# A change to a kernel

A Trainium2 kernel in Tile for eight cores. Each change is traced through the code before it is run; then its result is given, and at the end why.

## The inputs

From the reference program:

~~~python
D_MODEL = 1024
BATCH = 1
SEQ = 512
DEPTH = 1
N_MEM = 256
GRID_W = 64
EPS = 1e-6
ATT_HEADS = 8
ATT_KV_HEADS = 2
ATT_HEAD_DIM = 64
ATT_Q_DIM = ATT_HEADS * ATT_HEAD_DIM
ATT_KV_DIM = ATT_KV_HEADS * ATT_HEAD_DIM
ATT_BLOCK = 128
ROPE_THETA = 10000.0
ROPE_PAIRS_PER_AXIS = ATT_HEAD_DIM // 4
HG_HEADS = 4
HG_HEAD_K = 128
HG_HEAD_V = 128
HG_KEY_DIM = HG_HEADS * HG_HEAD_K
HG_VAL_DIM = HG_HEADS * HG_HEAD_V
HG_CHUNK = 32
MIX_WIDTH = ATT_Q_DIM + HG_VAL_DIM
IN_SPLITS = (ATT_Q_DIM, ATT_KV_DIM, ATT_KV_DIM, HG_KEY_DIM, HG_KEY_DIM, HG_KEY_DIM, HG_VAL_DIM, HG_VAL_DIM)
N_IN = ATT_Q_DIM + 2 * ATT_KV_DIM + 3 * HG_KEY_DIM + 2 * HG_VAL_DIM
X_HEADS = 4
X_HEAD_DIM = D_MODEL // X_HEADS
D_FF = 2816
CONV_W = 3
kernel_name = "hymba_axial_gqa_hgrn2_sandwich_convffn"
_drawn_inputs = setup_float32
def setup_float32(seed: int = 0) -> dict:
    key = jax.random.key(0)
    ks = jax.random.split(key, 22)
    f32 = jnp.float32
    L = DEPTH
    def nrm(k, shape, scale):
        return jax.random.normal(k, shape, f32) * scale
    def gain(k, shape):
        return 1.0 + nrm(k, shape, 0.05)
    return {
        "x": nrm(ks[0], (BATCH, SEQ, D_MODEL), 1.0),
        "mem": nrm(ks[1], (BATCH, N_MEM, D_MODEL), 1.0),
        "pre_mix_g": gain(ks[2], (L, D_MODEL)),
        "w_in": nrm(ks[3], (L, D_MODEL, N_IN), D_MODEL ** -0.5),
        "q_norm_g": gain(ks[4], (L, ATT_HEAD_DIM)),
        "k_norm_g": gain(ks[5], (L, ATT_HEAD_DIM)),
        "hg_lb": nrm(ks[6], (2, L + 1, HG_KEY_DIM), 0.5),
        "hg_out_norm_g": gain(ks[7], (L, HG_HEAD_V)),
        "w_out": nrm(ks[8], (L, MIX_WIDTH, D_MODEL), MIX_WIDTH ** -0.5),
        "post_mix_g": gain(ks[9], (L, D_MODEL)),
        "pre_x_g": gain(ks[10], (L, D_MODEL)),
        "mem_norm_g": gain(ks[11], (L, D_MODEL)),
        "w_xq": nrm(ks[12], (L, D_MODEL, D_MODEL), D_MODEL ** -0.5),
        "w_xkv": nrm(ks[13], (L, D_MODEL, 2 * D_MODEL), D_MODEL ** -0.5),
        "w_xo": nrm(ks[14], (L, D_MODEL, D_MODEL), D_MODEL ** -0.5),
        "post_x_g": gain(ks[15], (L, D_MODEL)),
        "pre_ffn_g": gain(ks[16], (L, D_MODEL)),
        "w_up": nrm(ks[17], (L, D_MODEL, 2 * D_FF), D_MODEL ** -0.5),
        "conv_w": nrm(ks[18], (L, CONV_W, 2 * D_FF), CONV_W ** -0.5),
        "conv_b": nrm(ks[19], (L, 2 * D_FF), 0.02),
        "w_down": nrm(ks[20], (L, D_FF, D_MODEL), D_FF ** -0.5),
        "post_ffn_g": gain(ks[21], (L, D_MODEL)),
    }
def setup_float32(seed=0):
    import zlib
    import numpy as np
    out = dict(_drawn_inputs(seed))
    spreads = {}
    factors = {'q_norm_g': 8.0, 'k_norm_g': 8.0, 'conv_b': 4.099, 'hg_lb': 2.879}
    for name, (base, spread) in spreads.items():
        noise = np.random.default_rng([zlib.crc32(name.encode()), seed]).standard_normal(out[name].shape)
        drawn = base * np.exp(spread * noise) if base else spread * noise
        out[name] = jnp.asarray(drawn.astype(out[name].dtype))
    for name, factor in factors.items():
        out[name] = (out[name] * factor).astype(out[name].dtype)
    return out
def setup_inputs():
    return {k: jnp.asarray(v).astype(jnp.bfloat16) for k, v in setup_float32(0).items()}
~~~

## The kernel

This version passes the check below.

~~~python
import numpy as np
import ml_dtypes
from concourse import mybir
import concourse.bass as bass
from concourse.kernels.custom_comms.mesh import tile_mesh_allgather_device, tile_mesh_alltoall_device
AF = mybir.ActivationFunctionType
ALU = mybir.AluOpType
AX = mybir.AxisListType
BF = mybir.dt.bfloat16
F32 = mybir.dt.float32
GROUPS = [list(range(8))]
EPS = 1e-6
LEVELS = (256, 128, 64, 32, 16, 8, 4, 2, 1)
def input_shard_spec():
    return {
        "mem": (None, "hbm", None),
        "w_xq": (None, None, ("core_a", "core_b")),
        "w_xo": (None, ("core_a", "core_b"), None),
        "hg_lb": (None, None, ("core_a", "core_b", "hbm")),
    }
def _constants():
    p = np.arange(128)
    ident = np.eye(128, dtype=np.float32)
    rot = np.zeros((128, 128), np.float32)
    for i in range(0, 128, 2):
        rot[i + 1, i] = -1.0
        rot[i, i + 1] = 1.0
    shift = np.zeros((128, 64), np.float32)
    shift[64 + np.arange(64), np.arange(64)] = 1.0
    bd = (p[:, None] // 64 == p[None, :] // 64).astype(np.float32) / 64.0
    pair = (p[:, None] % 64 == p[None, :] % 64).astype(np.float32)
    masks = []
    for b in (8, 4, 2, 1):
        same = p[:, None] // (2 * b) == p[None, :] // (2 * b)
        masks.append((same & (p[:, None] // b != p[None, :] // b)).astype(np.float32))
    masks.append(ident)
    cb = np.concatenate([ident, shift, bd] + masks, axis=1).astype(ml_dtypes.bfloat16)
    t = np.arange(512)
    inv = np.power(np.float32(10000.0), -np.arange(16, dtype=np.float32) / np.float32(16)).astype(np.float32)
    ang = np.concatenate([(t // 64)[:, None].astype(np.float32) * inv, (t % 64)[:, None].astype(np.float32) * inv], axis=1)
    rep = (p % 64) // 2
    cos = np.cos(ang)[:, rep].T.astype(np.float32)
    sin = np.sin(ang)[:, rep].T.astype(np.float32)
    parity = (p[:, None] // 64 == (np.arange(8)[None, :] % 2)).astype(np.float32)
    cf = np.concatenate([rot, pair, cos, sin, ident], axis=1).astype(np.float32)
    return cb, cf, parity
def kernel(tc, ins, outs):
    nc = tc.nc
    sy, ve, sc, gp, te = nc.sync, nc.vector, nc.scalar, nc.gpsimd, nc.tensor
    cb_np, cf_np, par_np = _constants()
    cb_d = nc.inline_tensor(cb_np, name="cb_const")
    cf_d = nc.inline_tensor(cf_np, name="cf_const")
    par_d = nc.inline_tensor(par_np, name="par_const")
    pid = sy.partition_id()
    pid_p = gp.partition_id()
    with tc.sbuf_pool(name="sb", bufs=1) as sb, tc.psum_pool(name="ps", bufs=1) as ps:
        sc.preload_act_table_set("natural_log_exp_and_others")
        def mm(name="mm"):
            return ps.tile([128, 512], F32, name=name, tag="mm", bufs=5)
        def trp(name="tr"):
            return ps.tile([128, 8, 128], BF, name=name, tag="tr", bufs=2)
        xx = sb.tile([128, 2, 4, 1024], BF, name="xx", tag="big16")
        xt, xs = xx[:, 0], xx[:, 1]
        xr = ins["x"][0].rearrange("(i p) d -> p i d", p=128)
        w_in = ins["w_in"][0].rearrange("(k p) n -> p k n", p=128)
        cb = sb.tile([128, cb_np.shape[1]], BF, name="cb")
        galA = sb.tile([8, 128], BF, name="galA")
        sy.dma_start(out=cb[:, 0:128], in_=cb_d[:, 0:128])
        sy.dma_start(out=xt[:, 0, :], in_=xr[:, 0, :])
        sy.dma_start(out=galA[:], in_=ins["pre_mix_g"][0].rearrange("(k p) -> k p", p=128))
        galB = sb.tile([2, 128], BF, name="galB")
        for d in range(2):
            sy.dma_start(out=galB[:, d * 64:d * 64 + 64], in_=ins["hg_lb"][d])
        for i in range(1, 4):
            sy.dma_start(out=xt[:, i, :], in_=xr[:, i, :])
        LR = sb.tile([128, 9, 2, 512], BF, name="LR", tag="LR")
        L, R = {}, {}
        for bi, b in enumerate(LEVELS):
            L[b] = LR[:, bi, 0]
            R[b] = LR[:, bi, 1]
        gall = sb.tile([44, 128], BF, name="gall")
        gp.memset(gall[:], 0.0)
        def after(op, dep, kind=mybir.DependencyClass.NoSync):
            tc.add_manual_dep(op.ins, dep.ins.name, mybir.DependencyInfo(kind, mybir.DependencyReason.DATA))
        def zero_level(bi, dep=None):
            op = gp.memset(LR[:, bi].rearrange("p a t -> p (a t)").bitcast(F32), 0.0)
            if dep is not None:
                after(op, dep)
        gp.dma_start(out=gall[33:34, 0:64], in_=ins["q_norm_g"][0:1, :])
        gp.dma_start(out=gall[33:34, 64:128], in_=ins["k_norm_g"][0:1, :])
        gp.dma_start(out=gall[32:33, :], in_=ins["hg_out_norm_g"][0:1, :])
        for i, nm in ((8, "mem_norm_g"), (16, "pre_x_g"), (36, "pre_ffn_g")):
            gall_op = gp.dma_start(out=gall[i:i + 8, :], in_=ins[nm][0].rearrange("(k p) -> k p", p=128))
        for bi in (8, 0, 1):
            zero_level(bi, gall_op)
        hw = sb.tile([128, 8192], BF, name="hw", tag="hw")
        xT = hw[:, 0:4096].rearrange("p (k t) -> p k t", k=8)
        Wa = hw[:, 4096:5632].rearrange("p (k t) -> p k t", k=8)
        Wv = hw[:, 5632:7168].rearrange("p (k t) -> p k t", k=8)
        Wc = hw[:, 7168:8192].rearrange("p (k t) -> p k t", k=8)
        sy.dma_start(out=Wa[:, :, 0:64], in_=w_in[:, :, bass.ds(pid * 64 + 1280, 64)])
        sy.dma_start(out=Wa[:, :, 64:128], in_=w_in[:, :, bass.ds(pid * 64 + 1792, 64)])
        sy.dma_start(out=Wc[:, :, 0:64], in_=w_in[:, :, bass.ds(pid * 64, 64)])
        sy.dma_start(out=Wc[:, :, 64:128], in_=w_in[:, :, bass.ds((pid // 4) * 64 + 512, 64)])
        sy.dma_start(out=Wa[:, :, 128:192], in_=w_in[:, :, bass.ds(pid * 64 + 768, 64)])
        sy.dma_start(out=Wv[:, :, 0:128], in_=w_in[:, :, bass.ds((pid // 2) * 128 + 2304, 128)])
        sy.dma_start(out=Wv[:, :, 128:192], in_=w_in[:, :, bass.ds((pid // 4) * 64 + 640, 64)])
        sy.dma_start(out=cb[:, 128:], in_=cb_d[:, 128:])
        cf = sb.tile([128, cf_np.shape[1]], F32, name="cf")
        sy.dma_start(out=cf[:], in_=cf_d[:])
        par = sb.tile([128, 1], F32, name="par")
        sy.dma_start(out=par[:], in_=par_d[:, bass.ds(pid, 1)])
        memt = sb.tile([128, 1024], BF, name="memt", tag="tb", bufs=3)
        sy.dma_start(out=memt[:], in_=ins["mem"][0])
        w_xkv = ins["w_xkv"][0].rearrange("(k p) n -> p k n", p=128)
        memw = sb.tile([128, 9216], BF, name="memw", tag="memw")
        wk = memw[:, 0:2048].rearrange("p (k n) -> p k n", k=8)
        wv = memw[:, 2048:4096].rearrange("p (k n) -> p k n", k=8)
        wq = memw[:, 4096:6144].rearrange("p (k n) -> p k n", k=8)
        wo = memw[:, 6144:8192].rearrange("p (k n) -> p k n", k=2)
        sy.dma_start(out=wq, in_=ins["w_xq"][0].rearrange("(k p) n -> p k n", p=128))
        sy.dma_start(out=wk, in_=w_xkv[:, :, bass.ds((pid // 2) * 256, 256)])
        sy.dma_start(out=wv, in_=w_xkv[:, :, bass.ds((pid // 2) * 256 + 1024, 256)])
        sy.dma_start(out=wo, in_=ins["w_xo"][0].rearrange("(k p) n -> p k n", p=128))
        whg = sb.tile([128, 8, 512], BF, name="whg", tag="whg")
        sy.dma_start(out=whg[:], in_=w_in[:, :, 2816:3328])
        wout = sb.tile([128, 8, 1024], BF, name="wout", tag="wout")
        w_out = ins["w_out"][0].rearrange("(k p) n -> p k n", p=128)
        for i in range(4):
            sy.dma_start(out=wout[:, 2 * i:2 * i + 2], in_=w_out[:, 2 * i:2 * i + 2])
        xown = sb.tile([128, 512], BF, name="xown")
        for h in range(2):
            sy.dma_start(out=xown[h * 64:h * 64 + 64, :], in_=ins["x"][0][bass.ds(pid * 64, 64), h * 512:h * 512 + 512])
        gb = sb.tile([128, 3, 512], BF, name="gb")
        for j, nm in enumerate(("post_mix_g", "post_x_g", "post_ffn_g")):
            for h in range(2):
                sy.dma_start(out=gb[h * 64:h * 64 + 64, j, :], in_=ins[nm][0:1, h * 512:h * 512 + 512].partition_broadcast(64))
        ident = cb[:, 0:128]
        shift = cb[:, 128:192]
        bd = cb[:, 192:320]
        masks = [cb[:, 320 + 128 * i:448 + 128 * i] for i in range(5)]
        rot = cf[:, 0:128]
        pair = cf[:, 128:256]
        cos = cf[:, 256:768]
        sin = cf[:, 768:1280]
        identf = cf[:, 1280:1408]
        ones = sb.tile([128, 512], BF, name="ones")
        ve.memset(ones[:], 1.0)
        o128 = sb.tile([128, 128], BF, name="o128")
        ve.memset(o128[:], 1.0 / 128.0)
        mhalf = sb.tile([128, 8], F32, name="mhalf")
        ve.memset(mhalf[:], -0.5)
        epst = sb.tile([128, 1], F32, name="epst")
        ve.memset(epst[:], EPS)
        E1 = sb.tile([128, 512], BF, name="E1")
        ve.memset(E1[:], 1.0)
        def tf(name):
            return sb.tile([128, 512], F32, name=name, tag="tf", bufs=6)
        order = tc.manual_schedule(engines={mybir.EngineType.PE, mybir.EngineType.Activation, mybir.EngineType.DVE})
        order.__enter__()
        ss = sb.tile([128, 4], F32, name="ss")
        mv = sb.tile([128, 4], F32, name="mv")
        rs = sb.tile([128, 4], F32, name="rs")
        rsb = sb.tile([128, 3, 4], BF, name="rsb")
        zp = mm("zp")
        for _ in range(5):
            te.matmul(zp[:], lhsT=ones[:, 0:128], rhs=ones[:], start=True, stop=True, skip_group_check=True)
        gpsA = ps.tile([128, 8], BF, name="gpsA", tag="tr", bufs=2)
        te.transpose(gpsA[:], galA[:], ident[0:8, 0:8])
        gtA = sb.tile([128, 8], F32, name="gtA")
        gtB = sb.tile([128, 8], BF, name="gtB")
        ve.tensor_copy(gtA[:], gpsA[:])
        ve.tensor_copy(gtB[:], gpsA[:])
        gpsB = ps.tile([128, 2], BF, name="gpsB", tag="mm", bufs=5)
        te.transpose(gpsB[:], galB[:], ident[0:2, 0:2])
        gtL = sb.tile([128, 2], F32, name="gtL")
        ve.tensor_copy(gtL[:], gpsB[:])
        lbm = sb.tile([128, 8], F32, name="lbm")
        ve.tensor_tensor(lbm[:, 0:1], gtL[:, 0:1], gtL[:, 1:2], ALU.max)
        ve.tensor_scalar(lbm[:, 1:3], gtL[:, 0:2], lbm[:, 0:1], None, ALU.subtract)
        def sq_x(i):
            junk = sb.tile([128, 1024], BF, name="junk", tag="tb", bufs=3)
            sc.activation(junk[:], xt[:, i, :], AF.Square, accum_out=ss[:, i:i + 1])
        def ev_x(i, tp):
            ve.tensor_copy(xT[:, :, i * 128:i * 128 + 128], tp[:])
        VA = sb.tile([128, 4, 192], BF, name="VA")
        vps = []
        def v_mm(i2):
            vp = mm("vp")
            for i1 in range(2):
                i = i2 * 2 + i1
                for k in range(8):
                    te.matmul(vp[:, i1 * 192:i1 * 192 + 192], lhsT=xT[:, k, i * 128:i * 128 + 128], rhs=Wv[:, k, :], start=k == 0, stop=k == 7)
            vps.append(vp)
        def v_ev(i):
            sc.mul(VA[:, i, :], vps[i // 2][:, (i % 2) * 192:(i % 2) * 192 + 192], rs[:, i:i + 1])
        V = VA[:, :, 0:128]
        AVd = sb.tile([128, 4, 2, 64], BF, name="AVd")
        Es, dfs = {}, {}
        EBIG = (256, 128, 64, 32)
        f, w = slice(0, 64), slice(64, 128)
        def lv_df(b, eng):
            n = 256 // b
            Dv = D[:].rearrange("p (n h b) -> p n h b", h=2, b=b)
            df = tf("df")
            dv = df[:].rearrange("p (n h b) -> p n h b", h=2, b=b)
            ref = Dv[:, :, 1, 0:1].to_broadcast([128, n, b])
            eng.tensor_tensor(dv[:, :, 0, :], ref, Dv[:, :, 0, :], ALU.subtract)
            dfs[b] = df
            return eng.tensor_tensor(dv[:, :, 1, :], Dv[:, :, 1, :], ref, ALU.subtract)
        def lv_exp(b, js=None):
            if b in EBIG:
                E = EE[:, EBIG.index(b)]
            else:
                E = sb.tile([128, 512], BF, name="E", tag="E", bufs=4)
            Es[b] = E
            if b >= 128:
                for j in (range(256 // b) if js is None else js):
                    m = j * 2 * b + b
                    c = m // 128 - 1
                    sc.activation(E[:, m - b:m], D[:, m - b:m], AF.Exp, bias=D[:, m:m + 1], scale=-1.0)
                    sc.activation(E[:, m:m + b], D[:, m:m + b], AF.Exp, bias=nD[:, c:c + 1], scale=1.0)
            else:
                sc.activation(E[:], dfs[b][:], AF.Exp)
        def lv_op(b, which, eng):
            def v(t):
                return t.rearrange("p (n h b) -> p n h b", h=2, b=b)
            E = E1 if b == 1 else Es[b]
            dst, src, part, half = {"Lf": (L, K, f, 0), "Lw": (L, K, w, 1), "Rf": (R, Q, f, 1), "Rw": (R, Q, w, 0)}[which]
            eng.tensor_tensor(v(dst[b])[part, :, half, :], v(E[:])[part, :, half, :], v(src[:])[part, :, half, :], ALU.mult)
        def lv_ops(b, pool=""):
            for which in ("Lf", "Lw", "Rf", "Rw"):
                lv_op(b, which, gp if which in pool.split() else ve)
        ops_ = ps.tile([128, 512], F32, name="ops", tag="acc", bufs=1)
        ams = {}
        send1 = sb.tile([128, 8, 64], BF, name="send1")
        zrow = send1[0:1].rearrange("p r j -> p (r j)")
        ve.memset(zrow, 0.0)
        def gram(b):
            gpz = mm("gpz")
            for i in range(4):
                s0 = i * 128
                te.matmul(gpz[:, s0:s0 + 128], lhsT=(L[b] if b else K)[:, s0:s0 + 128], rhs=(R[b] if b else Q)[:, s0:s0 + 128], start=True, stop=True)
            ams[b] = gpz
        def mask(b):
            Am = sb.tile([128, 4, 128], BF, name="Am", tag="Am", bufs=3)
            bi = (8, 4, 2, 1, 0).index(b)
            ve.tensor_tensor(Am[:], ams[b][:].rearrange("p (i t) -> p i t", i=4), masks[bi].unsqueeze(1).to_broadcast([128, 4, 128]), ALU.mult)
            ams[b] = Am
        def addv(b):
            for i in range(4):
                te.matmul(ops_[:, i * 128:i * 128 + 128], lhsT=V[:, i, :], rhs=ams[b][:, i, :], start=False, stop=False, skip_group_check=True)
        def warm(dst, n):
            for _ in range(n):
                te.matmul(dst[:], lhsT=ones[:, 0:128], rhs=ones[:], start=True, stop=True, skip_group_check=True)
        def fold(out, w, n, k0=0, k1=8):
            ve.tensor_tensor(out, w, gtB[:, k0:k1].unsqueeze(2).to_broadcast([128, k1 - k0, n]), ALU.mult)
        rbp = mm("rbp")
        for i in range(4):
            tp = trp()
            for k in range(8):
                te.transpose(tp[:, k, :], xt[:, i, k * 128:k * 128 + 128], ident)
            warm(zp, 1 if i < 3 else 5)
            sq_x(i)
            ev_x(i, tp)
            if i == 1:
                sc.activation(lbm[:, 3:5], lbm[:, 1:3], AF.Exp)
        fold(Wa[:, 0:2, 0:128], Wa[:, 0:2, 0:128], 128, 0, 2)
        ve.tensor_scalar(mv[:], ss[:], 1.0 / 1024, EPS, ALU.mult, ALU.add)
        sc.activation(rs[:], mv[:], AF.Ln)
        sc.activation(rs[:], rs[:], AF.Exp, scale=-0.5)
        fold(Wa[:, 2:5, 0:128], Wa[:, 2:5, 0:128], 128, 2, 5)
        fold(Wa[:, 5:8, 0:128], Wa[:, 5:8, 0:128], 128, 5, 8)
        ve.tensor_copy(rsb[:, 0, :], rs[:])
        ve.tensor_tensor(rsb[:, 1, :], rs[:], rsb[:, 0, :], ALU.subtract)
        ve.tensor_scalar(rsb[:, 2, :], mv[:], EPS, None, ALU.mult)
        rbc = sb.tile([128, 512], F32, name="rbc")
        Wp = sb.tile([128, 8, 128], F32, name="Wp", tag="A")
        Wh = sb.tile([128, 8, 128], BF, name="Wh")
        Wl = sb.tile([128, 8, 128], BF, name="Wl")
        for hf in range(2):
            h4 = slice(hf * 4, hf * 4 + 4)
            gp.tensor_tensor(Wp[:, h4], Wc[:, h4], gtA[:, h4].unsqueeze(2).to_broadcast([128, 4, 128]), ALU.mult)
        fold(Wh[:], Wc, 128)
        for hf in range(2):
            h4 = slice(hf * 4, hf * 4 + 4)
            wl_op = gp.tensor_tensor(Wl[:, h4], Wp[:, h4], Wh[:, h4], ALU.subtract)
        for bi in (5, 6, 7):
            zero_level(bi, wl_op)
        gps = ps.tile([128, 44], BF, name="gps", tag="tr", bufs=2)
        for k in range(8):
            te.matmul(zp[:], lhsT=Wa[:, k, 0:128], rhs=xT[:, k, :], start=k == 0, stop=k == 7)
            if k == 5:
                for i in range(4):
                    for a in range(2):
                        te.matmul(rbp[:, i * 128:i * 128 + 128], lhsT=rsb[:, a, i:i + 1].to_broadcast([128, 128]), rhs=ident, start=a == 0, stop=a == 1)
        sc.copy(rbc[:], rbp[:])
        cp = mm("cp")
        for k in range(8):
            te.matmul(cp[:], lhsT=Wh[:, k, :], rhs=xT[:, k, :], start=k == 0, stop=False)
        te.transpose(gps[:], gall[:], ident[0:44, 0:44])
        zr = tf("zr")
        ve.tensor_tensor(zr[:], zp[:], rbc[:], ALU.mult)
        ve.tensor_scalar(zr[:], zr[:], -40.0, None, ALU.max)
        ve.tensor_tensor(lbm[:, 5:6], lbm[:, 3:4], lbm[:, 4:5], ALU.add)
        ve.reciprocal(lbm[:, 5:6], lbm[:, 5:6])
        lb = sb.tile([128, 3], F32, name="lb")
        ve.tensor_tensor(lb[:, 0:1], lbm[:, 3:4], lbm[:, 5:6], ALU.mult)
        ve.tensor_tensor(lb[:, 1:2], lbm[:, 4:5], lbm[:, 5:6], ALU.mult)
        ve.tensor_scalar(lb[:, 0:1], lb[:, 0:1], 1e-18, None, ALU.max)
        ve.tensor_scalar(lb[:, 2:3], lb[:, 1:2], -1.0, None, ALU.mult)
        sc.activation(zr[:], zr[:], AF.Exp, scale=-1.0)
        sc.activation(zr[:], zr[:], AF.Ln, bias=1.0)
        gt = sb.tile([128, 44], F32, name="gt")
        fold(Wa[:, :, 128:192], Wa[:, :, 128:192], 64)
        ve.tensor_copy(gt[:], gps[:])
        for k in range(8):
            te.matmul(cp[:], lhsT=Wl[:, k, :], rhs=xT[:, k, :], start=False, stop=k == 7)
        qp = mm("qp")
        def qp_mm(k0, k1):
            for k in range(k0, k1):
                te.matmul(qp[0:64], lhsT=Wa[:, k, 128:192], rhs=xT[:, k, :], start=k == 0, stop=k == 7)
                te.matmul(qp[64:128], lhsT=Wa[:, k, 128:192], rhs=xT[:, k, :], start=k == 0, stop=k == 7)
        qp_mm(0, 4)
        sg = tf("sg")
        sc.activation(sg[:], zr[:], AF.Exp, scale=-1.0)
        X = tf("X")
        ve.memset(X[64:128, 0:1], 0.0)
        sc.activation(X[0:64, :], sg[0:64, :], AF.Ln, bias=lb[0:64, 0:1], scale=lb[0:64, 1:2])
        sc.activation(X[64:128, 1:512], sg[64:128, 0:511], AF.Ln, bias=lb[64:128, 0:1], scale=lb[64:128, 1:2])
        K = sb.tile([128, 512], BF, name="K")
        Q = sb.tile([128, 512], BF, name="Q")
        ve.tensor_scalar(K[:], sg[:], lb[:, 2:3], lb[:, 1:2], ALU.mult, ALU.add)
        fold(Wv[:, 0:4], Wv[:, 0:4], 192, 0, 4)
        cps = tf("cps")
        sc.mul(cps[:], cp[:], gt[:, 33:34])
        csq = sb.tile([128, 512], BF, name="csq", tag="jk", bufs=2)
        sc.activation(csq[:], cp[:], AF.Square)
        rp = mm("rp")
        te.matmul(rp[:], lhsT=rot, rhs=cps[:], start=True, stop=True)
        msp = mm("msp")
        te.matmul(msp[:], lhsT=bd, rhs=csq[:], start=True, stop=False, skip_group_check=True)
        for i in range(4):
            te.matmul(msp[:, i * 128:i * 128 + 128], lhsT=rsb[:, 2, i:i + 1].to_broadcast([128, 128]), rhs=ident, start=False, stop=True, skip_group_check=True)
        qp_mm(4, 8)
        y1 = tf("y1")
        y1_op = gp.tensor_tensor(y1[:], cps[:], cos, ALU.mult)
        D = sb.tile([128, 512], F32, name="D")
        ve.tensor_tensor_scan(D[:], ones[:], X[:], 0.0, ALU.mult, ALU.add)
        nD = sb.tile([128, 3], F32, name="nD")
        ve.tensor_scalar(nD[:], D[:].rearrange("p (a b) -> p a b", b=128)[:, 1:4, 0], -1.0, None, ALU.mult)
        lv_df(8, gp)
        df4_op = lv_df(4, gp)
        EE = sb.tile([128, 4, 512], BF, name="EE", tag="A")
        sc.activation(E1[:].rearrange("p (n h) -> p n h", h=2)[:, :, 0], X[:].rearrange("p (n h) -> p n h", h=2)[:, :, 1], AF.Exp)
        lv_exp(256)
        lv_exp(128, (0,))
        rst = tf("rst")
        sc.activation(rst[:], msp[:], AF.Ln)
        sc.activation(rst[:], rst[:], AF.Exp, scale=-0.5)
        fold(Wv[:, 4:8], Wv[:, 4:8], 192, 4, 8)
        vps = {}
        def v_mm(i):
            if i % 2 == 0:
                vps[i // 2] = mm("vp")
            vp, o = vps[i // 2], (i % 2) * 192
            for k in range(8):
                te.matmul(vp[:, o:o + 192], lhsT=xT[:, k, i * 128:i * 128 + 128], rhs=Wv[:, k, :], start=k == 0, stop=k == 7)
        v_mm(0)
        y2 = tf("y2")
        ve.tensor_tensor(y2[:], rp[:], sin, ALU.mult)
        ve.tensor_tensor(y2[:], y2[:], y1[:], ALU.add)
        lv_op(1, "Lf", ve)
        lv_op(1, "Lw", ve)
        lv_exp(128, (1,))
        y = sb.tile([128, 512], BF, name="y")
        ve.tensor_tensor(y[:], y2[:], rst[:], ALU.mult)
        lv_exp(8)
        kp = mm("kp")
        te.matmul(kp[0:64, :], lhsT=shift, rhs=y[:], start=True, stop=True)
        v_mm(1)
        kT = sb.tile([64, 512], BF, name="kT")
        sc.copy(kT[:], kp[0:64, :])
        qr = tf("qr")
        ve.tensor_tensor(qr[:], qp[:], rbc[:], ALU.mult)
        sq = tf("sq")
        ve.tensor_scalar(sq[:], qr[:], -40.0, None, ALU.max)
        lv_exp(4)
        v_ev(0)
        v_ev(1)
        sc.activation(sq[:], sq[:], AF.Exp, scale=-1.0)
        sc.activation(sq[:], sq[:], AF.Ln, bias=1.0)
        sc.activation(sq[:], sq[:], AF.Exp, scale=-1.0)
        lv_df(2, gp)
        hTo = sb.tile([128, 8, 64], BF, name="hTo")
        ho_op = gp.tensor_tensor(hTo[:], xT[:, :, bass.ds(pid_p * 64, 64)], gtA[:].unsqueeze(2).to_broadcast([128, 8, 64]), ALU.mult)
        after(ho_op, df4_op)
        for bi in (2, 3, 4):
            zero_level(bi, ho_op)
        rbo = sb.tile([128, 64], F32, name="rbo")
        rbo_op = gp.tensor_copy(rbo[:], rbc[:, bass.ds(pid_p * 64, 64)])
        after(rbo_op, df4_op)
        for b in (256, 128):
            lv_op(b, "Lf", ve)
            lv_op(b, "Lw", ve)
        mx = sb.tile([128, 4], F32, name="mx")
        spps = []
        for i in range(4):
            spp = mm("spp")
            te.matmul(spp[:], lhsT=y[0:64, i * 128:i * 128 + 128], rhs=kT[:], start=True, stop=True)
            spps.append(spp)
        v_mm(2)
        v_mm(3)
        wup = sb.tile([128, 8, 2, 352], BF, name="wup", tag="hw")
        w_up = ins["w_up"][0].rearrange("(k p) n -> p k n", p=128)
        for g in range(2):
            sy.dma_start(out=wup[:, :, g, :], in_=w_up[:, :, bass.ds(pid * 352 + g * 2816, 352)])
        cw = sb.tile([4, 2, 352], BF, name="cw")
        for g in range(2):
            sy.dma_start(out=cw[0:3, g, :], in_=ins["conv_w"][0][:, bass.ds(pid * 352 + g * 2816, 352)])
            sy.dma_start(out=cw[3:4, g, :], in_=ins["conv_b"][:, bass.ds(pid * 352 + g * 2816, 352)])
        for i in range(4):
            ve.reduce_max(mx[:, i:i + 1], spps[i][:], axis=AX.X)
        mxb = sb.tile([128, 4], BF, name="mxb")
        ve.tensor_scalar(mxb[:], mx[:], -1.0, None, ALU.mult)
        wqT = xx[:, 1, 2:4].rearrange("p a (k n) -> p a k n", k=8)
        def wq_tr(dc):
            tp = trp()
            for k in range(8):
                te.transpose(tp[:, k, :], wq[:, k, dc * 128:dc * 128 + 128], ident)
            return tp
        lv_df(64, gp)
        lv_df(32, gp)
        lv_df(16, gp)
        v_ev(2)
        v_ev(3)
        lv_exp(2)
        wqp = wq_tr(0)
        mtp = ps.tile([1, 512], BF, name="mtp", tag="mm", bufs=5)
        for i in range(4):
            te.transpose(mtp[0:1, i * 128:i * 128 + 128], mxb[:, i:i + 1], ident)
        nm = sb.tile([1, 512], BF, name="nm")
        ve.tensor_tensor(Q[:], qr[:], sq[:], ALU.mult)
        ve.tensor_copy(nm[:], mtp[:])
        tpm = trp()
        for k in range(8):
            te.transpose(tpm[:, k, :], memt[:, k * 128:k * 128 + 128], ident)
        mT = sb.tile([128, 8, 128], BF, name="mT", tag="tb", bufs=3)
        for d in range(2):
            gp.tensor_copy(AVd[:, :, d, :], VA[:, :, 128:192])
        PT = xx[:, 1, 0:2].rearrange("p a (b t) -> p (a b) t", b=2)
        gram(0)
        sc.copy(wqT[:, 0], wqp[:])
        def st(i):
            stp = mm("stp")
            te.matmul(stp[:], lhsT=kT[:, i * 128:i * 128 + 128], rhs=y[0:64, :], start=True, stop=False)
            te.matmul(stp[:], lhsT=ones[0:1, 0:128], rhs=nm[:], start=False, stop=True)
            sc.activation(PT[:, i, :], stp[:], AF.Exp, scale=0.125)
        def gram_ev(b):
            g_ = sb.tile([128, 4, 128], BF, name="gev", tag="gev", bufs=2)
            sc.copy(g_[:], ams[b][:].rearrange("p (i t) -> p i t", i=4))
            Am = sb.tile([128, 4, 128], BF, name="Am", tag="Am", bufs=3)
            bi = (8, 4, 2, 1, 0).index(b)
            gp.tensor_tensor(Am[:], g_[:], masks[bi].unsqueeze(1).to_broadcast([128, 4, 128]), ALU.mult)
            ams[b] = Am
        lv_op(1, "Rf", ve)
        lv_op(1, "Rw", ve)
        lv_ops(8, pool="Rw")
        gram_ev(0)
        st(0)
        st(1)
        lv_exp(64)
        gram(1)
        st(2)
        st(3)
        lv_ops(4, pool="Rw")
        te.matmul(ops_[:], lhsT=ones[0:1, 0:128], rhs=zrow, start=True, stop=False, skip_group_check=True)
        gram(8)
        lv_ops(2, pool="Rw")
        ve.tensor_tensor(mT[:], tpm[:], gt[:, 8:16].unsqueeze(2).to_broadcast([128, 8, 128]), ALU.mult)
        gram(4)
        gram_ev(1)
        lv_exp(32)
        lv_exp(16)
        lv_ops(64, pool="Rw")
        mask(8)
        den = mm("den")
        for i in range(4):
            te.matmul(den[:], lhsT=ones[:, 0:128], rhs=PT[:, i, :], start=i == 0, stop=i == 3)
        addv(0)
        oa = mm("oa")
        for i in range(4):
            te.matmul(oa[:], lhsT=AVd[:, i], rhs=PT[:, i, :], start=i == 0, stop=i == 3)
        mss = sb.tile([128, 4], F32, name="mss")
        rsmb = sb.tile([128, 2], BF, name="rsmb")
        rden = tf("rden")
        sc.activation(rden[:], den[:], AF.Ln)
        sc.activation(rden[:], rden[:], AF.Exp, scale=-1.0)
        lv_ops(32, pool="Rw")
        for b in (128, 256):
            lv_op(b, "Rf", ve)
            lv_op(b, "Rw", ve)
        mask(4)
        lv_ops(16)
        gram(2)
        wqp = wq_tr(1)
        addv(8)
        kps = mm("kps")
        for dc in range(2):
            for k in range(8):
                te.matmul(kps[:, dc * 128:dc * 128 + 128], lhsT=wk[:, k, dc * 128:dc * 128 + 128], rhs=mT[:, k, :], start=k == 0, stop=k == 7)
        junk = sb.tile([128, 1024], BF, name="junk", tag="tb", bufs=3)
        sc.activation(junk[:], memt[:], AF.Square, accum_out=mss[:, 0:1])
        sc.activation(mss[:, 1:2], mss[:, 0:1], AF.Ln, bias=epst[:], scale=1.0 / 1024)
        sc.activation(mss[:, 2:3], mss[:, 1:2], AF.Exp, scale=-0.5)
        sc.copy(wqT[:, 1], wqp[:])
        sendA = sb.tile([128, 8, 64], BF, name="sendA")
        ve.scalar_tensor_tensor(sendA[:], oa[:].rearrange("p (r j) -> p r j", r=8), par[:], rden[:].rearrange("p (r j) -> p r j", r=8), ALU.mult, ALU.mult)
        recvA = sb.tile([128, 8, 64], BF, name="recvA")
        tile_mesh_alltoall_device(tc, recvA[:], sendA[:], replica_groups=GROUPS, stream="a0")
        mask(2)
        ve.tensor_copy(rsmb[:, 0:1], mss[:, 2:3])
        ve.tensor_tensor(rsmb[:, 1:2], mss[:, 2:3], rsmb[:, 0:1], ALU.subtract)
        addv(1)
        addv(4)
        rmp = ps.tile([128, 128], F32, name="rmp", tag="mm", bufs=5)
        rmb = sb.tile([128, 128], F32, name="rmb")
        KT = sb.tile([128, 2, 128], BF, name="KT")
        gz = sb.tile([128, 256], F32, name="gz")
        sG = sb.tile([128, 8, 128], BF, name="sG")
        GA = sb.tile([128, 8, 8, 128], BF, name="GA")
        HA = sb.tile([128, 8, 1024], BF, name="HA", tag="big16")
        A = sb.tile([128, 4, 512], BF, name="A", tag="A")
        apA = [mm("apA"), mm("apA")]
        apB = []
        for i in range(4):
            ap_, s0 = apA[i // 2], i * 128
            o0 = (i % 2) * 256
            d0 = o0 + (i % 2) * 128
            te.matmul(ap_[:, d0:d0 + 128], lhsT=L[64][:, s0:s0 + 128], rhs=R[64][:, s0:s0 + 128], start=True, stop=False, skip_group_check=True)
            for j in range(2):
                c, o = s0 + j * 64, d0 + j * 64
                te.matmul(ap_[j * 64:j * 64 + 64, o:o + 64], lhsT=L[32][:, c:c + 64], rhs=R[32][:, c:c + 64], start=False, stop=False, skip_group_check=True)
            for j in range(4):
                c, o = s0 + j * 32, d0 + j * 32
                te.matmul(ap_[j * 32:j * 32 + 32, o:o + 32], lhsT=L[16][:, c:c + 32], rhs=R[16][:, c:c + 32], start=False, stop=True, skip_group_check=True)
            if i == 1:
                for a in range(2):
                    te.matmul(rmp[:], lhsT=rsmb[:, a:a + 1].to_broadcast([128, 128]), rhs=ident, start=a == 0, stop=a == 1)
                ve.tensor_copy(rmb[:], rmp[:])
                ve.tensor_tensor(KT[:], kps[:, 0:256].rearrange("p (a n) -> p a n", a=2), rmb[:].unsqueeze(1).to_broadcast([128, 2, 128]), ALU.mult)
        for i in range(4):
            s0, t1 = i * 128, (i ^ 1) * 128
            o1 = (i % 2) * 256 + ((i ^ 1) % 2) * 128
            te.matmul(apA[i // 2][:, o1:o1 + 128], lhsT=L[128][:, s0:s0 + 128], rhs=R[128][:, t1:t1 + 128], start=True, stop=True, skip_group_check=True)
        A2 = A[:].rearrange("p a t -> p (a t)")
        sc.copy(A2[:, 0:512], apA[0][:])
        ve.tensor_copy(A2[:, 512:1024], apA[1][:])
        for a in range(2):
            ap_ = mm("apB")
            t0 = 256 if a == 0 else 0
            for i1 in range(2):
                s0 = (a * 2 + i1) * 128
                te.matmul(ap_[:, i1 * 256:i1 * 256 + 256], lhsT=L[256][:, s0:s0 + 128], rhs=R[256][:, t0:t0 + 256], start=True, stop=True)
            apB.append(ap_)
        sc.copy(A2[:, 1024:1536], apB[0][:])
        ve.tensor_copy(A2[:, 1536:2048], apB[1][:])
        addv(2)
        for hf in range(2):
            gps_ = mm("gps_")
            for k4 in range(4):
                k = hf * 4 + k4
                for dc in range(2):
                    te.matmul(gps_[:, k4 * 128:k4 * 128 + 128], lhsT=wqT[:, dc, k, :], rhs=KT[:, dc, :], start=dc == 0, stop=dc == 1)
            if hf == 0:
                ve.tensor_copy(sG[:, 0:4, :], gps_[:].rearrange("p (k n) -> p k n", k=4))
        for i in range(4):
            t0 = 256 * (i // 2)
            te.matmul(ops_[:, t0:t0 + 256], lhsT=V[:, i, :], rhs=A2[:, i * 256:i * 256 + 256], start=False, stop=False, skip_group_check=True)
        for i in range(4):
            t0 = 256 * (1 - i // 2)
            te.matmul(ops_[:, t0:t0 + 256], lhsT=V[:, i, :], rhs=A2[:, 1024 + i * 256:1280 + i * 256], start=False, stop=True, skip_group_check=True)
        sd_op = sc.copy(send1[:], ops_[:].rearrange("p (r j) -> p r j", r=8))
        recv1 = sb.tile([128, 8, 64], BF, name="recv1")
        tile_mesh_alltoall_device(tc, recv1[:], send1[:], replica_groups=GROUPS, stream="a1")
        sc.copy(sG[:, 4:8, :], gps_[:].rearrange("p (k n) -> p k n", k=4))
        tile_mesh_allgather_device(tc, GA[:].rearrange("p r k n -> p r (k n)"), sG[:].rearrange("p k n -> p (k n)"), "R p f -> S p R f", replica_groups=GROUPS, stream="g")
        gtp = mm("gtp")
        for h in range(4):
            for k in range(8):
                te.matmul(gtp[:, h * 64:h * 64 + 64], lhsT=whg[:, k, h * 128:h * 128 + 128], rhs=hTo[:, k, :], start=k == 0, stop=k == 7)
        def rowmm(dst, chunks, start=True, stop=True):
            n = len(chunks)
            for j, (lt, rh) in enumerate(chunks):
                for h in range(2):
                    if isinstance(dst, tuple):
                        for c in range(2):
                            te.matmul(dst[c][h * 64:h * 64 + 64, 0:256], lhsT=lt, rhs=rh[:, h * 512 + c * 256:h * 512 + c * 256 + 256], start=start and j == 0, stop=stop and j == n - 1)
                    else:
                        te.matmul(dst[h * 64:h * 64 + 64, :], lhsT=lt, rhs=rh(h), start=start and j == 0, stop=stop and j == n - 1)
        attT = sb.tile([128, 4, 64], BF, name="attT")
        rva = recvA[:].rearrange("p (h two) j -> p h two j", two=2)
        ve.tensor_tensor(attT[:], rva[:, :, 0, :], rva[:, :, 1, :], ALU.add)
        vps_ = mm("vps_")
        for dc in range(2):
            for k in range(8):
                te.matmul(vps_[:, dc * 128:dc * 128 + 128], lhsT=wv[:, k, dc * 128:dc * 128 + 128], rhs=mT[:, k, :], start=k == 0, stop=k == 7)
        mp = (mm("mp"), mm("mp"))
        rowmm(mp, [(attT[:, j, :], wout[:, j, :]) for j in range(2)], stop=False)
        gg = sb.tile([128, 256], F32, name="gg")
        ve.tensor_tensor(gz[:].rearrange("p (h j) -> p h j", h=4), gtp[:, 0:256].rearrange("p (h j) -> p h j", h=4), rbo[:].unsqueeze(1).to_broadcast([128, 4, 64]), ALU.mult)
        ve.tensor_scalar(gg[:], gz[:], -40.0, None, ALU.max)
        sc.activation(gg[:], gg[:], AF.Exp, scale=-1.0)
        rv = recv1[:].rearrange("p (h two) j -> p h two j", two=2)
        osum = sb.tile([128, 4, 64], F32, name="osum")
        ve.tensor_tensor(osum[:], rv[:, :, 0, :], rv[:, :, 1, :], ALU.add)
        VT = sb.tile([128, 2, 128], BF, name="VT")
        ve.tensor_copy(VT[:], vps_[:, 0:256].rearrange("p (a n) -> p a n", a=2))
        osq = sb.tile([128, 256], BF, name="osq")
        osf = osum[:].rearrange("p h j -> p (h j)")
        sc.activation(osq[:], osf, AF.Square)
        sc.activation(gg[:], gg[:], AF.Ln, bias=1.0)
        sc.activation(gg[:], gg[:], AF.Exp, scale=-1.0)
        omp = mm("omp")
        te.matmul(omp[:, 0:256], lhsT=o128[:], rhs=osq[:], start=True, stop=True)
        rowmm(mp, [(attT[:, j, :], wout[:, j, :]) for j in range(2, 4)], start=False, stop=False)
        gate = sb.tile([128, 256], F32, name="gate")
        ve.scalar_tensor_tensor(gate[:], gz[:], gt[:, 32:33], gg[:], ALU.mult, ALU.mult)
        og = sb.tile([128, 256], F32, name="og")
        ve.tensor_tensor(og[:], osf, gate[:], ALU.mult)
        org = sb.tile([128, 256], F32, name="org")
        sc.activation(org[:], omp[:, 0:256], AF.Ln, bias=epst[:])
        sc.activation(org[:], org[:], AF.Exp, scale=-0.5)
        hps = []
        for hf in range(2):
            hps_ = mm("hps_")
            for dc in range(2):
                te.matmul(hps_[:], lhsT=VT[:, dc, :], rhs=wo[:, dc, hf * 512:hf * 512 + 512], start=dc == 0, stop=dc == 1)
            hps.append(hps_)
        recT = sb.tile([128, 4, 64], BF, name="recT")
        ve.tensor_tensor(recT[:].rearrange("p h j -> p (h j)"), og[:], org[:], ALU.mult)
        sH = sb.tile([128, 1024], BF, name="sH")
        sc.mul(sH[:, 0:512], hps[0][:], mss[:, 2:3])
        ve.tensor_scalar(sH[:, 512:1024], hps[1][:], mss[:, 2:3], None, ALU.mult)
        tile_mesh_allgather_device(tc, HA[:], sH[:], "R p f -> S p R f", replica_groups=GROUPS, stream="h")
        sp = (mm("sp"), mm("sp"))
        rowmm(mp, [(recT[:, j, :], wout[:, 4 + j, :]) for j in range(4)], start=False)
        lo, hi = slice(0, 256), slice(256, 512)
        def stat_gain(src, st, out, g):
            jk = sb.tile([128, 512], BF, name="jk", tag="jk", bufs=2)
            for c, sl_, co, so in ((0, lo, 1, hi), (1, hi, 0, lo)):
                sc.activation(jk[:, sl_], src[c][:, 0:256], AF.Square, accum_out=st[:, c:c + 1])
                ve.tensor_tensor(out[:, so], src[co][:, 0:256], g[:, so], ALU.mult)
        def pairsum(s, cols):
            pp = mm("pp")
            for c in range(cols):
                te.matmul(pp[:, 0:1], lhsT=pair, rhs=s[:, c:c + 1], start=c == 0, stop=c == cols - 1)
            return pp
        def rstd(dst, src):
            sc.activation(dst, src, AF.Ln, bias=epst[:], scale=1.0 / 1024)
            sc.activation(dst, dst, AF.Exp, scale=-0.5)
        st_ = sb.tile([128, 24], F32, name="st_")
        lo, hi = slice(0, 256), slice(256, 512)
        mpg = tf("mpg")
        stat_gain(mp, st_[:, 0:2], mpg, gb[:, 0, :])
        warm(sp[0], 2)
        pp1 = pairsum(st_[:, 0:2], 2)
        rstd(st_[:, 2:3], pp1[:, 0:1])
        x1 = sb.tile([128, 512], F32, name="x1")
        for c in (lo, hi):
            x1_op = ve.scalar_tensor_tensor(x1[:, c], mpg[:, c], st_[:, 2:3], xown[:, c], ALU.mult, ALU.add)
        warm(sp[0], 3)
        w_dn = ins["w_down"][0]
        wdn = []
        late = sb.tile([128, 8192], BF, name="late", tag="wout")
        wd_parts = [sb.tile([128, n, 3, 1024], BF, name=f"wd{gi}", tag=tag) for gi, (tag, n) in enumerate((("memw", 3), ("LR", 3), ("whg", 1)))]
        wds = [p_[:, i] for p_, n in zip(wd_parts, (3, 3, 1)) for i in range(n)] + [late[:, 4096:7168].rearrange("p (a n) -> p a n", a=3)]
        def load_wd(q, after):
            wd = wds[q]
            s = q
            for dma in (sy.dma_start(out=wd[:, 0:2, :], in_=w_dn[s * 352:s * 352 + 256, :].rearrange("(j p) n -> p j n", p=128)),
                        sy.dma_start(out=wd[0:96, 2, :], in_=w_dn[s * 352 + 256:s * 352 + 352, :])):
                tc.add_manual_dep(dma.ins, after.ins.name, mybir.DependencyInfo(mybir.DependencyClass.Sync, mybir.DependencyReason.DATA))
            wdn.append(wd)
        for q in range(4):
            load_wd(q, x1_op)
        x1T = sb.tile([128, 4, 128], BF, name="x1T")
        tps = [ps.tile([128, 2, 128], F32, name="tr", tag="tr", bufs=2) for _ in range(2)]
        gx = gt[:, 16:24].rearrange("p (h j) -> p j h", h=2)
        for j2 in range(2):
            for j in (2 * j2, 2 * j2 + 1):
                te.transpose(tps[j2][:, j % 2, :], x1[:, j * 128:j * 128 + 128], identf)
            if j2 == 0:
                warm(sp[0], 1)
            js = slice(2 * j2, 2 * j2 + 2)
            ve.tensor_tensor(x1T[:, js].rearrange("p j (h r) -> p j h r", h=2), tps[j2][:].rearrange("p j (h r) -> p j h r", h=2),
                             gx[:, js].unsqueeze(3).to_broadcast([128, 2, 2, 64]), ALU.mult)
        jk = sb.tile([128, 512], BF, name="jk", tag="jk", bufs=2)
        sc.activation(jk[:], x1[:], AF.Square, accum_out=st_[:, 3:4])
        GAv = GA[:].rearrange("p r k n -> p k r n")
        order_k = [(hf, j) for j2 in range(2) for hf in range(2) for j in (2 * j2, 2 * j2 + 1)]
        def sp_mm(ks, start, stop):
            for n, (hf, j) in enumerate(ks):
                for h in range(2):
                    for c in range(2):
                        te.matmul(sp[c][h * 64:h * 64 + 64, 0:256], lhsT=x1T[:, j, hf * 64:hf * 64 + 64], rhs=GAv[:, hf * 4 + j, h * 4 + c * 2:h * 4 + c * 2 + 2, :],
                                  start=start and n == 0, stop=stop and n == len(ks) - 1)
        sp_mm(order_k[0:4], True, False)
        pp2 = pairsum(st_[:, 3:4], 1)
        rstd(st_[:, 4:5], pp2[:, 0:1])
        ve.tensor_scalar(st_[:, 5:6], pp2[:, 0:1], 1.0 / 1024, EPS, ALU.mult, ALU.add)
        sm = sb.tile([128, 8], F32, name="sm")
        ve.tensor_scalar(sm[:, 7:8], st_[:, 4:5], 1.0 / 16, None, ALU.mult)
        sp_mm(order_k[4:8], False, True)
        yp = (mm("yp"), mm("yp"))
        warm(yp[0], 7)
        P = sb.tile([128, 2, 256], BF, name="P")
        rsm = sb.tile([128, 2], F32, name="rsm")
        Pn = sb.tile([128, 512], BF, name="Pn", tag="ph")
        for h in range(2):
            ve.reduce_max(sm[:, h:h + 1], sp[h][:, 0:256], axis=AX.X)
            ve.tensor_scalar(sm[:, 2 + h:3 + h], sm[:, h:h + 1], sm[:, 7:8], -1.0, ALU.mult, ALU.mult)
        PnT = sb.tile([128, 4, 128], BF, name="PnT")
        tps = [trp(), trp()]
        for h in range(2):
            sc.activation(P[:, h, :], sp[h][:, 0:256], AF.Exp, bias=sm[:, 2 + h:3 + h], scale=sm[:, 7:8], accum_out=sm[:, 4 + h:5 + h])
            ve.reciprocal(rsm[:, h:h + 1], sm[:, 4 + h:5 + h])
            ve.tensor_scalar(Pn[:, h * 256:h * 256 + 256], P[:, h, :], rsm[:, h:h + 1], None, ALU.mult)
        for h in range(2):
            for j in (2 * h, 2 * h + 1):
                te.transpose(tps[h][:, j, :], Pn[:, j * 128:j * 128 + 128], ident)
            ve.tensor_copy(PnT[:, 2 * h:2 * h + 2], tps[h][:, 2 * h:2 * h + 2, :])
        rowmm(yp, [(PnT[:, c, hh * 64:hh * 64 + 64], HA[:, (hh * 2 + c // 2) * 2 + c % 2, :]) for c2 in range(2) for hh in range(2) for c in (2 * c2, 2 * c2 + 1)])
        up0 = mm("up")
        warm(up0, 2)
        ypg = tf("ypg")
        stat_gain(yp, st_[:, 20:22], ypg, gb[:, 1, :])
        pp3 = pairsum(st_[:, 20:22], 2)
        jk = sb.tile([128, 512], BF, name="jk", tag="jk", bufs=2)
        ve.scalar_tensor_tensor(jk[:], x1[:], 2.0, ypg[:], ALU.mult, ALU.mult, accum_out=st_[:, 8:9])
        jk = sb.tile([128, 512], BF, name="jk", tag="jk", bufs=2)
        sc.activation(jk[:, hi], ypg[:, hi], AF.Square, accum_out=st_[:, 9:10])
        ve.scalar_tensor_tensor(jk[:, lo], ypg[:, lo], 1.0, ypg[:, lo], ALU.mult, ALU.mult, accum_out=st_[:, 14:15])
        rstd(st_[:, 7:8], pp3[:, 0:1])
        ve.tensor_scalar(st_[:, 10:11], st_[:, 9:10], st_[:, 7:8], st_[:, 8:9], ALU.mult, ALU.add)
        ve.tensor_scalar(st_[:, 15:16], st_[:, 14:15], st_[:, 7:8], None, ALU.mult)
        ve.tensor_scalar(st_[:, 11:12], st_[:, 7:8], 1.0 / 1024, None, ALU.mult)
        x2 = sb.tile([128, 512], F32, name="x2")
        for c in (lo, hi):
            ve.scalar_tensor_tensor(x2[:, c], ypg[:, c], st_[:, 7:8], x1[:, c], ALU.mult, ALU.add)
        warm(up0, 3)
        pp4 = mm("pp")
        te.matmul(pp4[:, 0:1], lhsT=pair, rhs=st_[:, 10:11], start=True, stop=False)
        te.matmul(pp4[:, 0:1], lhsT=pair, rhs=st_[:, 15:16], start=False, stop=True)
        sc.activation(st_[:, 13:14], pp4[:, 0:1], AF.Ln, bias=st_[:, 5:6], scale=st_[:, 11:12])
        sc.activation(st_[:, 13:14], st_[:, 13:14], AF.Exp, scale=-0.5)
        sc.preload_act_table_set("silu_and_others")
        h3 = sb.tile([128, 512], BF, name="h3", tag="ph")
        h3T = sb.tile([128, 4, 128], BF, name="h3T")
        h3A = late[:, 0:4096].rearrange("p (j r n) -> p j r n", j=4, r=8)
        gf = gt[:, 36:44].rearrange("p (h j) -> p j h", h=2)
        tps = [trp(), trp()]
        warm(up0, 4)
        for c in (lo, hi):
            ve.tensor_scalar(h3[:, c], x2[:, c], st_[:, 13:14], None, ALU.mult)
        for j in range(4):
            te.transpose(tps[j // 2][:, j, :], h3[:, j * 128:j * 128 + 128], ident)
        for j in range(4):
            ve.tensor_tensor(h3T[:, j].rearrange("p (h r) -> p h r", h=2), tps[j // 2][:, j].rearrange("p (h r) -> p h r", h=2),
                             gf[:, j].unsqueeze(2).to_broadcast([128, 2, 64]), ALU.mult)
            tile_mesh_allgather_device(tc, h3A[:, j], h3T[:, j], "R p f -> S p R f", replica_groups=GROUPS, stream=f"h3{j}")
        cwp = ps.tile([128, 6, 4], BF, name="cwp", tag="tr", bufs=2)
        for g in range(2):
            for j in range(3):
                w_ = 128 if j < 2 else 96
                te.transpose(cwp[0:w_, g * 3 + j, :], cw[:, g, j * 128:j * 128 + w_], ident[0:4, 0:4])
        cwt = sb.tile([128, 6, 4], F32, name="cwt")
        for g in range(2):
            ve.tensor_copy(cwt[:, g * 3:g * 3 + 2, :], cwp[:, g * 3:g * 3 + 2, :])
            ve.tensor_copy(cwt[0:96, g * 3 + 2, :], cwp[0:96, g * 3 + 2, :])
        warm(up0, 8)
        h3v = [h3A[:, j].rearrange("p r (h t) -> p h r t", h=2) for j in range(4)]
        dp = (ps.tile([128, 512], F32, name="dp", tag="acc", bufs=1), ps.tile([128, 512], F32, name="dp1", tag="tr", bufs=2))
        def up_mm(up, j, g, q):
            w_ = 128 if j < 2 else 96
            for h in range(2):
                op = te.matmul(up[0:w_, :], lhsT=wup[:, h * 4 + q, g, j * 128:j * 128 + w_], rhs=h3v[q][:, h], start=q == 0 and h == 0, stop=q == 3 and h == 1)
            return op
        recvs = []
        acts = [sb.tile([128, 8, 64], BF, name=f"act{j}") for j in range(3)]
        ve.memset(acts[2][96:128], 0.0)
        for j in range(3):
            w_ = 128 if j < 2 else 96
            ups = [up0 if j == 0 else mm("up"), mm("up")]
            if j == 0:
                for q in range(4):
                    for g in range(2):
                        op = up_mm(ups[g], j, g, q)
                        if q == 0 and g == 0:
                            up_op = op
                for q in range(4, 8):
                    load_wd(q, up_op)
            else:
                for g in range(2):
                    for q in range(4):
                        up_mm(ups[g], j, g, q)
            cv = [tf("cv0"), tf("cv1")]
            def taps(g, t0, t1, first):
                up, a_, c_ = ups[g], cv[g], cwt[0:w_, g * 3 + j, :]
                l0, r1 = max(t0, 1), min(t1, 511)
                if first:
                    sc.activation(a_[0:w_, t0:t1], up[0:w_, t0:t1], AF.Identity, bias=c_[:, 3:4], scale=c_[:, 1:2])
                else:
                    ve.scalar_tensor_tensor(a_[0:w_, l0:t1], up[0:w_, l0 - 1:t1 - 1], c_[:, 0:1], a_[0:w_, l0:t1], ALU.mult, ALU.add)
                    ve.scalar_tensor_tensor(a_[0:w_, t0:r1], up[0:w_, t0 + 1:r1 + 1], c_[:, 2:3], a_[0:w_, t0:r1], ALU.mult, ALU.add)
            sl = tf("sl")
            taps(0, 0, 512, True)
            taps(0, 0, 512, False)
            taps(1, 0, 512, True)
            sc.activation(sl[0:w_, :], cv[0][0:w_, :], AF.Silu)
            taps(1, 0, 512, False)
            if j == 2:
                sc.preload_act_table_set("natural_log_exp_and_others")
            act = acts[j]
            (ve if j == 2 else gp).tensor_tensor(act[0:w_].rearrange("p r j -> p (r j)"), sl[0:w_, :], cv[1][0:w_, :], ALU.mult)
            ra = late[:, 7168 + j * 512:7680 + j * 512] if j < 2 else sb.tile([128, 512], BF, name="ra2", tag="ph")[:]
            ra = ra.rearrange("p (r n) -> p r n", r=8)
            tile_mesh_alltoall_device(tc, ra, act[:], replica_groups=GROUPS, stream=f"ffn{j}")
            recvs.append((ra, w_))
        n = 0
        for j in range(3):
            ra, w_ = recvs[j]
            for s in range(8):
                for h in range(2):
                    for c in range(2):
                        te.matmul(dp[c][h * 64:h * 64 + 64, 0:256], lhsT=ra[0:w_, s, :], rhs=wdn[s][0:w_, j, h * 512 + c * 256:h * 512 + c * 256 + 256], start=n == 0, stop=n == 23)
                n += 1
        x3 = tf("x3")
        stat_gain(dp, st_[:, 16:18], x3, gb[:, 2, :])
        pp5 = pairsum(st_[:, 16:18], 2)
        rstd(st_[:, 18:19], pp5[:, 0:1])
        xo = sb.tile([128, 512], BF, name="xo")
        allx = sb.tile([128, 2, 8, 256], BF, name="allx", tag="big16")
        for i, c in enumerate((lo, hi)):
            ve.scalar_tensor_tensor(xo[:, c], x3[:, c], st_[:, 18:19], x2[:, c], ALU.mult, ALU.add)
            tile_mesh_allgather_device(tc, allx[:, i], xo[:, c], "R p f -> S p R f", replica_groups=GROUPS, stream=f"o{i}")
        order.__exit__(None, None, None)
        ov = outs[0][0].rearrange("(s r) n -> r s n", s=8)
        for i in range(2):
            for h in range(2):
                (sc if h else sy).dma_start(out=ov[:, :, h * 512 + i * 256:h * 512 + i * 256 + 256], in_=allx[h * 64:h * 64 + 64, i])
~~~

## The check

Each version is built for the chip and then run in the instruction-level simulator with its race detector on. The run must end, and the outputs must be finite and agree with the reference within bounds. A version can fail by a data race, a semaphore race, a deadlock, NaN or inf, wrong values, a read of memory that it has not written, or a refusal by the build. The simulator fills memory that was never written with NaN and refuses most reads of bytes that still belong to an earlier tile. Tile gives a tile its slot at its first write; tiles of one tag take their slots in the order in which the code first writes them, while other ready work may be reordered; a deadlock over slots is found when the kernel is built.

## Change 1, to the kernel above

~~~diff
--- before.py
+++ after.py
@@ -377,6 +377,7 @@
         ve.tensor_tensor(y[:], y2[:], rst[:], ALU.mult)
         lv_exp(8)
         kp = mm("kp")
+        warm(kp, 2)
         te.matmul(kp[0:64, :], lhsT=shift, rhs=y[:], start=True, stop=True)
         v_mm(1)
         kT = sb.tile([64, 512], BF, name="kT")
@@ -410,7 +411,6 @@
             te.matmul(spp[:], lhsT=y[0:64, i * 128:i * 128 + 128], rhs=kT[:], start=True, stop=True)
             spps.append(spp)
         v_mm(2)
-        v_mm(3)
         wup = sb.tile([128, 8, 2, 352], BF, name="wup", tag="hw")
         w_up = ins["w_up"][0].rearrange("(k p) n -> p k n", p=128)
         for g in range(2):
@@ -432,8 +432,6 @@
         lv_df(64, gp)
         lv_df(32, gp)
         lv_df(16, gp)
-        v_ev(2)
-        v_ev(3)
         lv_exp(2)
         wqp = wq_tr(0)
         mtp = ps.tile([1, 512], BF, name="mtp", tag="mm", bufs=5)
@@ -442,15 +440,15 @@
         nm = sb.tile([1, 512], BF, name="nm")
         ve.tensor_tensor(Q[:], qr[:], sq[:], ALU.mult)
         ve.tensor_copy(nm[:], mtp[:])
-        tpm = trp()
-        for k in range(8):
-            te.transpose(tpm[:, k, :], memt[:, k * 128:k * 128 + 128], ident)
+        v_mm(3)
         mT = sb.tile([128, 8, 128], BF, name="mT", tag="tb", bufs=3)
-        for d in range(2):
-            gp.tensor_copy(AVd[:, :, d, :], VA[:, :, 128:192])
         PT = xx[:, 1, 0:2].rearrange("p a (b t) -> p (a b) t", b=2)
         gram(0)
         sc.copy(wqT[:, 0], wqp[:])
+        v_ev(2)
+        v_ev(3)
+        for d in range(2):
+            gp.tensor_copy(AVd[:, :, d, :], VA[:, :, 128:192])
         def st(i):
             stp = mm("stp")
             te.matmul(stp[:], lhsT=kT[:, i * 128:i * 128 + 128], rhs=y[0:64, :], start=True, stop=False)
@@ -466,9 +464,12 @@
         lv_op(1, "Rf", ve)
         lv_op(1, "Rw", ve)
         lv_ops(8, pool="Rw")
+        st(0)
         gram_ev(0)
-        st(0)
         st(1)
+        tpm = trp()
+        for k in range(8):
+            te.transpose(tpm[:, k, :], memt[:, k * 128:k * 128 + 128], ident)
         lv_exp(64)
         gram(1)
         st(2)
~~~

### Trace

1. Hunks in diff order.
 - `warm(kp, 2)`: two extra 512-column matmuls into `kp` (PSUM tag "mm", 5 slots).
 - `v_mm(3)` leaves its place before `wup`; it reads `xT` and `Wv` (tile `hw`, tag "hw", one slot) and writes `vps[1]`.
 - `v_ev(2)`, `v_ev(3)` leave their place before `lv_exp(2)`.
 - The `tpm` transposes (tag "tr", 2 slots) leave; `v_mm(3)` lands after the `nm` copy. Both `v_ev` and the `AVd` copies land after the `wqT` copy.
 - `st(0)` moves ahead of `gram_ev(0)`; `tpm` lands after `st(1)`.

2. `warm(kp, 2)`: operands are `ones`, set by `ve.memset(ones[:], 1.0)`. Output is 512 fp32, one bank. Does leftover data reach `kT`? The next matmul writes `kp[0:64, :]` with `start=True`. The Trainium skill's PSUM page says such a write clears the bits of its bank and quadrants and overwrites, and that matmuls complete in program order. `kT` reads only `kp[0:64, :]`. Rows 64 to 127 hold 128.0 and nobody reads them.

3. Slot for `kp`: its first write no longer follows `y`. Live "mm" tiles there are `qp`, `rp`, `msp`, `vp0`; `kp` is the fifth. `zp` ended at `zr`, `rbp` at `sc.copy(rbc[:], rbp[:])`, `cp` at `csq`. All those readers precede on DVE or ACT and need no later PE work, so the slot arrives.

4. Does `wup` overwrite `xT` and `Wv` before the moved `v_mm(3)` reads them? `wup` has `tag="hw"`, and its first DMA is now written before `v_mm(3)`. A tile's release depends on all its accessors, so `wup` gets the slot only after the eight k trips of `v_mm(3)`, i = 3, as well as the Pool read for `hTo`. The inversion delays the load instead of racing it.

5. Can that delay become a cycle? `manual_schedule` names PE, Activation and DVE; the SP loads sit outside it. Before `v_mm(3)`, PE needs `wq` (loaded far earlier), `mxb` from the four `reduce_max`, and slots. None needs `wup` or `cw`. Later SP users (`load_wd`) depend on `x1_op` or `up_op`, far after. The first `wup` reader is `up_mm`, later on PE. PE reaches `v_mm(3)` without SP, then SP proceeds. No cycle shows.

6. "mm" slots around the move. `spp` 0 to 3 plus `vps[1]` make five, opened at `v_mm(2)` because `if i % 2 == 0`. The five former holders end at `qr`, `y2`, `rst`, `v_ev(0)`/`v_ev(1)` and `kT`, all placed earlier. `mtp` needs one `spp`, freed by `reduce_max`. `v_mm(3)` adds no tile: columns 192 to 383 of `vps[1]`. Its k = 0 start clears bits across the bank, but columns 0 to 191 finished at `v_mm(2)`, and only bits are cleared.

7. Bank sharing: does ACT read `vps[1]` while PE writes it? Both `v_ev` calls now follow both `v_mm` calls in the text, so Tile makes them wait on the tile. `rs` is long ready.

8. `gram(0)` and `st`: PE order is `mtp`, `v_mm(3)`, `gram(0)`, `st(0)`, `st(1)`, `tpm`, `gram(1)`. `gram(0)` needs `Q`, which DVE writes before `nm`. `st(0)` needs `nm`. Live tiles reach `vps[1]`, `mtp`, `gpz`, `stp0`, `stp1`: five. `gram(1)` needs one more: `vps[1]` is freed by `v_ev(3)`, `mtp` by the `nm` copy. `st(2)` takes the other, and `st(3)` needs `gpz` or `stp0`, freed by ACT. ACT order `wqT`, `v_ev(2)`, `v_ev(3)`, exp of `st(0)`, `gram_ev(0)`, exp of `st(1)` matches what PE makes; no wait points backward.

9. `tpm`: "tr" then holds `wqp` and `tpm`, two slots; `gps` ended at the `gt` copy. `mT`, the only reader, stands after `lv_ops(2, pool="Rw")`, still after the new transposes. The second `wq_tr` takes the slot freed by `wqT[:, 0]`. `memt` is still live for the later Square; the "tb" first-write order is unchanged.

10. `AVd`: `gp.tensor_copy` reads `VA[:, :, 128:192]` for all four i. In the new text `v_ev(2)` and `v_ev(3)` precede it, so no unwritten quarter is read. Pool touches only SBUF. `addv(0)` and `oa` follow.

11. Weighing: arithmetic is untouched and every producer still precedes its reader. The riskiest access is `v_mm(3)` reading `hw` after `wup` is written in the text; `wup = sb.tile(..., tag="hw")` makes that an ordinary slot wait, on a queue PE does not need there. A slot deadlock at build is the residual risk. Forecast: a pass.

Verdict before the run: it passes the check (chance of passing: 84 in 100).

### Result

The version passed the check.

## Why change 1 passed

A near version read memory that it had not written, or went out of bounds:

~~~text
concourse.bass_interp.WorkerFailure: Worker process crashed during simulation: 1 (exit code 1), 2 (exit code 1), 3 (exit code 1), 4 (exit code 1), 5 (exit code 1), 6 (exit code 1), 7 (exit code 1), 8 (exit code 1)
Worker 1 raised RuntimeError: Attempt to read data for sbuf tensor VA_201 (id: 34) accessed memory that's partially uninitialized
(The other workers' errors are in this exception's `raised`, and on stderr.)
~~~

From that version to this one:

~~~diff
--- before.py
+++ after.py
@@ -443,6 +443,4 @@
         v_mm(3)
         mT = sb.tile([128, 8, 128], BF, name="mT", tag="tb", bufs=3)
-        for d in range(2):
-            gp.tensor_copy(AVd[:, :, d, :], VA[:, :, 128:192])
         PT = xx[:, 1, 0:2].rearrange("p a (b t) -> p (a b) t", b=2)
         gram(0)
@@ -450,4 +448,6 @@
         v_ev(2)
         v_ev(3)
+        for d in range(2):
+            gp.tensor_copy(AVd[:, :, d, :], VA[:, :, 128:192])
         def st(i):
             stp = mm("stp")
~~~

The change moves `v_ev(2)` and `v_ev(3)`, which write `VA[:, 2, :]` and `VA[:, 3, :]`, from before `lv_exp(2)` to after `sc.copy(wqT[:, 0], wqp[:])`. The place easiest to break is their reader, `gp.tensor_copy(AVd[:, :, d, :], VA[:, :, 128:192])`, which takes all four blocks and runs on Pool, an engine that `manual_schedule` does not name.

The near version differs only there: the `for d in range(2):` loop stood after `mT` and before `gram(0)`, above both `v_ev` calls. A read waits only for writes already written in the code above it. Blocks 0 and 1 had `v_ev(0)` and `v_ev(1)` above them; blocks 2 and 3 had nothing, so the copy could run first. The message names `VA_201` and "partially uninitialized", which fits two of four blocks. It does not name the instruction; but the two versions differ only in the place of the `AVd` loop, and its copy is the only reader of `VA` above the two writers.

In this version the loop follows `v_ev(3)`, so the copy waits for both writes. The original kernel had the same protection, with the `v_ev` calls above the loop. The deciding rule, dependency by order of writing, is read from the code and agrees with the message. The pass settles nothing about the chip.

The trace in hindsight. Step 10 decided it: it saw that the copy reads all four `i` and that `v_ev(2)` and `v_ev(3)` precede it in the new text, which is exactly where the near version failed. Step 11 named `v_mm(3)` reading `hw` as the riskiest access; the near run points rather to the `VA` read that step 10 closed. Steps 3, 6, 8 and 9 recount correctly: five "mm" tiles and two "tr" tiles at most. The pass settles the slot deadlock that step 11 left open, since the build found none, and the delayed `wup` load of steps 4 and 5.

To carry over. When writes to parts of a tile are moved later in the code, find every reader of any of those parts, on whatever engine, and check that each still stands below the moved writes that it reads.
